# Big-expert gated MLP: the three precision passes of w1 and w3 accumulate in one PSUM range, and Silu and the gating product read PSUM directly

A Trainium2 kernel in raw Bass, reviewed for correctness before it was run.

## The reference

~~~python
import math
import jax
import jax.numpy as jnp
from jax import lax
import numpy as np
D_MODEL = 1024
BATCH = 1
SEQ = 256
DEPTH = 2
DEC_BATCH = 8
DEC_SEQ = 1
PAST_LEN = 256
PAGE_SIZE = 128
N_HEADS = 16
HEAD_DIM = D_MODEL // N_HEADS
MOBA_BLOCK = 256
MOBA_TOPK = 3
QUERY_CHUNK = 64
CONV_WIDTH = 31
D_FF = 2816
N_EXPERTS = 8
MOE_TOPK = 2
D_FF_EXPERT = 3584
EXPERT_GROUP = 128
N_ATTN_LAYERS = (DEPTH + 1) // 2
N_CONV_LAYERS = DEPTH // 2
LN_EPS = 1e-5
DEEPNORM_ALPHA = (2 * DEPTH) ** 0.25
DEEPNORM_BETA = (8 * DEPTH) ** -0.25
kernel_name = 'moba_conformer_moe_decoder_step'
def _layernorm(x, g, b):
    xf = x.astype(jnp.float32)
    mu = jnp.mean(xf, axis=-1, keepdims=True)
    var = jnp.mean(jnp.square(xf - mu), axis=-1, keepdims=True)
    y = (xf - mu) * lax.rsqrt(var + LN_EPS) * g.astype(jnp.float32) + b.astype(jnp.float32)
    return y.astype(x.dtype)
def _adaln(c, w, b):
    m = (jax.nn.silu(c) @ w + b).reshape(c.shape[0], 6, 1, D_MODEL)
    return [m[:, k] for k in range(6)]
def _modulate(x, shift, scale):
    return x * (1 + scale) + shift
def _alibi_slopes():
    return 2.0 ** (-8.0 * jnp.arange(1, N_HEADS + 1, dtype=jnp.float32) / N_HEADS)
def _qkv(h, w_qkv):
    n, t, _ = h.shape
    qkv = (h @ w_qkv).reshape(n, t, 3, N_HEADS, HEAD_DIM)
    return qkv[:, :, 0], qkv[:, :, 1], qkv[:, :, 2]
def _moba_core(q, qpos, k_seq, v_seq):
    nq = q.shape[0]
    seq_len = k_seq.shape[0]
    nb = -(-seq_len // MOBA_BLOCK)
    pad = nb * MOBA_BLOCK - seq_len
    kb = jnp.pad(k_seq, ((0, pad), (0, 0), (0, 0))).reshape(nb, MOBA_BLOCK, N_HEADS, HEAD_DIM).transpose(2, 0, 1, 3)
    vb = jnp.pad(v_seq, ((0, pad), (0, 0), (0, 0))).reshape(nb, MOBA_BLOCK, N_HEADS, HEAD_DIM).transpose(2, 0, 1, 3)
    kmean = jnp.mean(kb, axis=2, dtype=jnp.float32)
    own = qpos // MOBA_BLOCK
    gate = jnp.einsum('qhd,hnd->qhn', q.astype(jnp.float32), kmean)
    fully_past = jnp.arange(nb)[None, None, :] < own[:, None, None]
    gate = jnp.where(fully_past, gate, -jnp.inf)
    kk = min(MOBA_TOPK, nb)
    _, top = lax.top_k(gate, kk)
    sel_ok = jnp.broadcast_to(jnp.arange(kk)[None, None, :] < own[:, None, None], (nq, N_HEADS, kk))
    blocks = jnp.concatenate([top, jnp.broadcast_to(own[:, None, None], (nq, N_HEADS, 1)).astype(top.dtype)], axis=-1)
    blk_ok = jnp.concatenate([sel_ok, jnp.ones((nq, N_HEADS, 1), dtype=bool)], axis=-1)
    hidx = jnp.arange(N_HEADS)[None, :, None]
    kg = kb[hidx, blocks]
    vg = vb[hidx, blocks]
    kpos = blocks[..., None] * MOBA_BLOCK + jnp.arange(MOBA_BLOCK)
    dist = qpos[:, None, None, None] - kpos
    ok = blk_ok[..., None] & (dist >= 0)
    s = jnp.einsum('qhd,qhjkd->qhjk', q, kg, preferred_element_type=jnp.float32) * (HEAD_DIM ** -0.5)
    s = s - _alibi_slopes()[None, :, None, None] * dist.astype(jnp.float32)
    s = jnp.where(ok, s, -jnp.inf)
    p = jax.nn.softmax(s.reshape(nq, N_HEADS, -1), axis=-1).reshape(s.shape)
    return jnp.einsum('qhjk,qhjkd->qhd', p.astype(vg.dtype), vg).astype(q.dtype)
def _moba_prompt(q, k, v):
    b, s = q.shape[:2]
    nc = s // QUERY_CHUNK
    q_items = q.reshape(b * nc, QUERY_CHUNK, N_HEADS, HEAD_DIM)
    pos_items = jnp.tile(jnp.arange(s, dtype=jnp.int32).reshape(nc, QUERY_CHUNK), (b, 1))
    b_items = jnp.repeat(jnp.arange(b, dtype=jnp.int32), nc)
    out = lax.map(lambda it: _moba_core(it[0], it[1], k[it[2]], v[it[2]]), (q_items, pos_items, b_items))
    return out.reshape(b, s, N_HEADS, HEAD_DIM)
def _moba_sample(q, k_new, v_new, cache_k, cache_v, layer, page_table):
    ds = q.shape[1]
    past_len = page_table.shape[1] * PAGE_SIZE
    qpos = past_len + jnp.arange(ds, dtype=jnp.int32)
    def one(it):
        qn, kn, vn, pt = it
        k_seq = jnp.concatenate([cache_k[layer, pt].reshape(past_len, N_HEADS, HEAD_DIM), kn.astype(cache_k.dtype)], axis=0)
        v_seq = jnp.concatenate([cache_v[layer, pt].reshape(past_len, N_HEADS, HEAD_DIM), vn.astype(cache_v.dtype)], axis=0)
        return _moba_core(qn, qpos, k_seq, v_seq)
    return lax.map(one, (q, k_new, v_new, page_table))
def _conv_module(h, hist, w_pw1, b_pw1, w_dw, b_dw, ln_gain, ln_bias, w_pw2, b_pw2):
    a, g = jnp.split(h @ w_pw1 + b_pw1, 2, axis=-1)
    u = a * jax.nn.sigmoid(g)
    up = jnp.concatenate([hist.astype(u.dtype), u], axis=1)
    y = lax.conv_general_dilated(up, w_dw[:, None, :].astype(u.dtype), (1,), 'VALID',
                                 dimension_numbers=('NWC', 'WIO', 'NWC'),
                                 feature_group_count=D_MODEL) + b_dw
    y = jax.nn.silu(_layernorm(y, ln_gain, ln_bias))
    return y @ w_pw2 + b_pw2, up[:, -(CONV_WIDTH - 1):]
def _swiglu(h, w1, w3, w2):
    return (jax.nn.silu(h @ w1) * (h @ w3)) @ w2
def _moe(h, w_router, b_router, w1, w3, w2):
    t, d = h.shape
    logits = (h @ w_router + b_router).astype(jnp.float32)
    top_l, top_e = lax.top_k(logits, MOE_TOPK)
    gates = jax.nn.softmax(top_l, axis=-1)
    n_assign = t * MOE_TOPK
    e_flat = top_e.reshape(-1)
    t_flat = jnp.repeat(jnp.arange(t, dtype=jnp.int32), MOE_TOPK)
    g_flat = gates.reshape(-1)
    order = jnp.argsort(e_flat)
    e_s, t_s, g_s = e_flat[order], t_flat[order], g_flat[order]
    counts = jnp.bincount(e_flat, length=N_EXPERTS)
    starts = jnp.cumsum(counts) - counts
    padded = (counts + EXPERT_GROUP - 1) // EXPERT_GROUP * EXPERT_GROUP
    pad_end = jnp.cumsum(padded)
    pad_start = pad_end - padded
    slot = pad_start[e_s] + jnp.arange(n_assign) - starts[e_s]
    n_grp = -(-n_assign // EXPERT_GROUP) + N_EXPERTS
    buf = jnp.zeros((n_grp * EXPERT_GROUP, d), h.dtype).at[slot].set(h[t_s])
    grp_e = jnp.minimum(jnp.searchsorted(pad_end, jnp.arange(n_grp) * EXPERT_GROUP, side='right'), N_EXPERTS - 1)
    def expert_group(args):
        xg, e = args
        return (jax.nn.silu(xg @ w1[e]) * (xg @ w3[e])) @ w2[e]
    out = lax.map(expert_group, (buf.reshape(n_grp, EXPERT_GROUP, d), grp_e)).reshape(-1, d)
    return jax.ops.segment_sum(out[slot] * g_s[:, None].astype(h.dtype), t_s, num_segments=t)
def setup_inputs(seed: int = 0) -> dict:
    key = jax.random.key(seed)
    ks = jax.random.split(key, 32)
    D = D_MODEL
    n_pages = PAST_LEN // PAGE_SIZE
    n_phys = (DEC_BATCH * n_pages * 5) // 4
    def nrm(k, shape, scale):
        return jax.random.normal(k, shape, jnp.float32) * scale
    page_table = jax.random.permutation(ks[5], n_phys)[: DEC_BATCH * n_pages].reshape(DEC_BATCH, n_pages).astype(jnp.int32)
    return {
        'x_prompt': nrm(ks[0], (BATCH, SEQ, D), 1.0),
        'x_sample': nrm(ks[1], (DEC_BATCH, DEC_SEQ, D), 1.0),
        'cache_k': nrm(ks[2], (N_ATTN_LAYERS, n_phys, PAGE_SIZE, N_HEADS, HEAD_DIM), 1.0),
        'cache_v': nrm(ks[3], (N_ATTN_LAYERS, n_phys, PAGE_SIZE, N_HEADS, HEAD_DIM), 1.0),
        'state_conv': nrm(ks[4], (N_CONV_LAYERS, DEC_BATCH, CONV_WIDTH - 1, D), 0.5),
        'page_table': page_table,
        'c_prompt': nrm(ks[6], (BATCH, D), 1.0),
        'c_sample': nrm(ks[7], (DEC_BATCH, D), 1.0),
        'ada_w': nrm(ks[8], (DEPTH, D, 6 * D), 0.5 * D ** -0.5),
        'ada_b': nrm(ks[9], (DEPTH, 6 * D), 0.02),
        'ln_g': 1.0 + nrm(ks[10], (DEPTH, 2, D), 0.02),
        'ln_b': nrm(ks[11], (DEPTH, 2, D), 0.02),
        'attn_w_qkv': nrm(ks[12], (N_ATTN_LAYERS, D, 3 * D), D ** -0.5),
        'attn_w_o': nrm(ks[13], (N_ATTN_LAYERS, D, D), DEEPNORM_BETA * D ** -0.5),
        'conv_w_pw1': nrm(ks[14], (N_CONV_LAYERS, D, 2 * D), D ** -0.5),
        'conv_b_pw1': nrm(ks[15], (N_CONV_LAYERS, 2 * D), 0.02),
        'conv_w_dw': nrm(ks[16], (N_CONV_LAYERS, CONV_WIDTH, D), CONV_WIDTH ** -0.5),
        'conv_b_dw': nrm(ks[17], (N_CONV_LAYERS, D), 0.02),
        'conv_ln_g': 1.0 + nrm(ks[18], (N_CONV_LAYERS, D), 0.02),
        'conv_ln_b': nrm(ks[19], (N_CONV_LAYERS, D), 0.02),
        'conv_w_pw2': nrm(ks[20], (N_CONV_LAYERS, D, D), DEEPNORM_BETA * D ** -0.5),
        'conv_b_pw2': nrm(ks[21], (N_CONV_LAYERS, D), 0.02),
        'ffn_w1': nrm(ks[22], (N_ATTN_LAYERS, D, D_FF), D ** -0.5),
        'ffn_w3': nrm(ks[23], (N_ATTN_LAYERS, D, D_FF), D ** -0.5),
        'ffn_w2': nrm(ks[24], (N_ATTN_LAYERS, D_FF, D), DEEPNORM_BETA * D_FF ** -0.5),
        'moe_w_router': nrm(ks[25], (N_CONV_LAYERS, D, N_EXPERTS), D ** -0.5),
        'moe_b_router': nrm(ks[26], (N_CONV_LAYERS, N_EXPERTS), 0.01),
        'moe_w1': nrm(ks[27], (N_CONV_LAYERS, N_EXPERTS, D, D_FF_EXPERT), D ** -0.5),
        'moe_w3': nrm(ks[28], (N_CONV_LAYERS, N_EXPERTS, D, D_FF_EXPERT), D ** -0.5),
        'moe_w2': nrm(ks[29], (N_CONV_LAYERS, N_EXPERTS, D_FF_EXPERT, D), DEEPNORM_BETA * D_FF_EXPERT ** -0.5),
    }
def reference(x_prompt, x_sample, cache_k, cache_v, state_conv, page_table, c_prompt, c_sample,
              ada_w, ada_b, ln_g, ln_b, attn_w_qkv, attn_w_o,
              conv_w_pw1, conv_b_pw1, conv_w_dw, conv_b_dw, conv_ln_g, conv_ln_b, conv_w_pw2, conv_b_pw2,
              ffn_w1, ffn_w3, ffn_w2, moe_w_router, moe_b_router, moe_w1, moe_w3, moe_w2):
    b, s, d = x_prompt.shape
    db, ds, _ = x_sample.shape
    yp, ys = x_prompt, x_sample
    kp_l, vp_l, ks_l, vs_l, cp_l, cs_l = [], [], [], [], [], []
    for i in range(DEPTH):
        j = i // 2
        shm_p, scm_p, gm_p, shf_p, scf_p, gf_p = _adaln(c_prompt, ada_w[i], ada_b[i])
        shm_s, scm_s, gm_s, shf_s, scf_s, gf_s = _adaln(c_sample, ada_w[i], ada_b[i])
        hp = _modulate(yp, shm_p, scm_p)
        hs = _modulate(ys, shm_s, scm_s)
        if i % 2 == 0:
            qp, kp, vp = _qkv(hp, attn_w_qkv[j])
            qs, kq, vq = _qkv(hs, attn_w_qkv[j])
            mp = _moba_prompt(qp, kp, vp).reshape(b, s, d) @ attn_w_o[j]
            ms = _moba_sample(qs, kq, vq, cache_k, cache_v, j, page_table).reshape(db, ds, d) @ attn_w_o[j]
            kp_l.append(kp)
            vp_l.append(vp)
            ks_l.append(kq)
            vs_l.append(vq)
        else:
            conv_args = (conv_w_pw1[j], conv_b_pw1[j], conv_w_dw[j], conv_b_dw[j],
                         conv_ln_g[j], conv_ln_b[j], conv_w_pw2[j], conv_b_pw2[j])
            mp, cp = _conv_module(hp, jnp.zeros((b, CONV_WIDTH - 1, d), hp.dtype), *conv_args)
            ms, cs = _conv_module(hs, state_conv[j], *conv_args)
            cp_l.append(cp)
            cs_l.append(cs)
        yp = _layernorm(DEEPNORM_ALPHA * yp + (1 + gm_p) * mp, ln_g[i, 0], ln_b[i, 0])
        ys = _layernorm(DEEPNORM_ALPHA * ys + (1 + gm_s) * ms, ln_g[i, 0], ln_b[i, 0])
        hp = _modulate(yp, shf_p, scf_p)
        hs = _modulate(ys, shf_s, scf_s)
        if i % 2 == 0:
            fp = _swiglu(hp, ffn_w1[j], ffn_w3[j], ffn_w2[j])
            fs = _swiglu(hs, ffn_w1[j], ffn_w3[j], ffn_w2[j])
        else:
            fp = _moe(hp.reshape(b * s, d), moe_w_router[j], moe_b_router[j], moe_w1[j], moe_w3[j], moe_w2[j]).reshape(b, s, d)
            fs = _moe(hs.reshape(db * ds, d), moe_w_router[j], moe_b_router[j], moe_w1[j], moe_w3[j], moe_w2[j]).reshape(db, ds, d)
        yp = _layernorm(DEEPNORM_ALPHA * yp + (1 + gf_p) * fp, ln_g[i, 1], ln_b[i, 1])
        ys = _layernorm(DEEPNORM_ALPHA * ys + (1 + gf_s) * fs, ln_g[i, 1], ln_b[i, 1])
    return (yp, ys, jnp.stack(kp_l), jnp.stack(vp_l), jnp.stack(ks_l), jnp.stack(vs_l), jnp.stack(cp_l), jnp.stack(cs_l))
_drawn_inputs = setup_inputs
def setup_inputs(seed=0):
    import zlib
    import numpy as np
    out = dict(_drawn_inputs(seed))
    spreads = {}
    factors = {'conv_b_pw1': 2.754,
     'conv_b_dw': 2.699,
     'conv_ln_g': 13.896,
     'conv_ln_b': 26.953,
     'conv_b_pw2': 3.435,
     'moe_b_router': 10.621}
    for name, (base, spread) in spreads.items():
        noise = np.random.default_rng([zlib.crc32(name.encode()), seed]).standard_normal(out[name].shape)
        drawn = base * np.exp(spread * noise) if base else spread * noise
        out[name] = jnp.asarray(drawn.astype(out[name].dtype))
    for name, factor in factors.items():
        out[name] = (out[name] * factor).astype(out[name].dtype)
    return out
~~~

## The kernel before

This version passed the check below.

Parts that the change does not touch are left out, as marked.

~~~python
from contextlib import ExitStack
import concourse.bass as bass
from concourse import mybir
F32 = mybir.dt.float32
F32R = mybir.dt.float32r
I32 = mybir.dt.int32
U32 = mybir.dt.uint32
ALU = mybir.AluOpType
ACT = mybir.ActivationFunctionType
AX = mybir.AxisListType
P = 128
D = 1024
KC = D // P
TP = 256
NS = 8
T = TP + NS
TILES = ((0, 128), (128, 128), (256, NS))
H, HD = 16, 64
PAST = 256
PAGES = PAST // P
CW = 31
FF = 2816
FM = FF // P
NE = 8
FE = 3584
SMALL = 64
COLUMNS = 3 * NE
MAX_SMALL = NE
MAX_LARGE = 2 * T // (SMALL + 1)
LIST = MAX_SMALL + MAX_LARGE + 2
PE_TAPS = 13
DIAGS = 12
ALPHA = float(4.0 ** 0.25)
EPS = 1e-5
MASKED = -1e30
RING = 7
SLOTW = 2048
UNITS = 2
UW = SLOTW // UNITS
SPLITS = 4
AHEAD = SPLITS // UNITS
TURN = 2
PARTS = 4
NBANK = 6
PRM_LNG, PRM_LNB, PRM_PW1, PRM_BDW, PRM_CLG, PRM_CLB, PRM_PW2, PRM_DW = 96, 128, 160, 176, 184, 192, 200, 256
CHUNKS = ((0, 2), (2, 2), (4, 2), (6, 1))
NCH = len(CHUNKS)
WBUF = 3
# ... lines 49 to 57 left out
EXPERT_SLOTS = expert_slots()
ES = len(EXPERT_SLOTS)
LAST_W1 = [EXPERT_SLOTS.index(("w1", p, 2 * CHUNKS[p][1] - 1)) for p in range(NCH)]
LAST_W3 = [EXPERT_SLOTS.index(("w3", p, 2 * CHUNKS[p][1] - 1)) for p in range(NCH)]
TURN_AT = [n + 2 for n in LAST_W3]
TURN_HALVES = {n + b: (p, b) for p, n in enumerate(TURN_AT[:-1]) for b in range(2)}
ROWS_AT_SMALL = (ES - 7, ES - 6)
Y_AT = (2, 5)
FIRST_ROWS_AT, FIRST_COLS_AT = 4, 6
GATE_AT, GATE_ROWS_AT, NEXT_AT, GATHER_AT = 10, 24, 24, ES - 5
BIG = (208, 176)
WIDE = max(BIG)
FIXED = 1 + len(BIG)
GROUPS = FE // 256
BEHIND = 2
# ... lines 73 to 83 left out
BIG_SLOTS = big_slots()
assert len(BIG_SLOTS) == ES
Y_BIG_AT = (1, 3)
BIG_GATE_AT, BIG_NEXT_AT = 10, 13
TAIL = ES - BEHIND - 1
def build(nc, x_prompt, x_sample, cache_k, cache_v, state_conv, page_table, c_prompt, c_sample,
# ... lines 90 to 94 left out
    with ctx:
        def sb(name, shape, dt=F32, at=ctx):
            return at.enter_context(nc.sbuf_tensor(name, shape, dt))
        sems = {}
        def ev(name):
            if name not in sems:
                sems[name] = ctx.enter_context(nc.semaphore(name))
# ... lines 102 to 137 left out
        banks = ctx.enter_context(nc.psum_tensor("banks", [P, 8, 512], F32))
# ... lines 139 to 151 left out
        A = carve(0)
# ... lines 153 to 175 left out
        PD = std[0:NS, 0:P]
# ... lines 177 to 187 left out
        B = carve(0)
        sg = B(2 * T).rearrange("p (i t) -> p i t", i=2)
        gm = B(2 * T).rearrange("p (i t) -> p i t", i=2)
        C = carve(0)
        st_rows = C(2 * D).rearrange("p (i n) -> p i n", i=2)
        _ = C(KC * T - 2 * D)
# ... lines 194 to 209 left out
        x_s = sb("x_s", [P, KC, 2, SMALL], F32R, at=moe)
        x_all = sb("x_all", [P, KC * 2 * WIDE], F32R, at=moe)
        x_m = x_all[:, 0:2 * KC * P].rearrange("p (s k n) -> p s k n", s=2, k=KC)
        x_big = [x_all[:, 0:KC * 2 * w].rearrange("p (k n) -> p k n", k=KC) for w in BIG]
        g_buf = sb("g_buf", [P, 2, SLOTW], F32R, at=moe)
        h_rows = sb("h_rows", [P, 2, 1024], at=moe)
        g_cols = roots[:, 0:512]
        sel_s = sb("sel_s", [P, 3, 3 * SMALL], F32R, at=moe)
        sel_m = sb("sel_m", [P, 3, WIDE], F32R, at=moe)
        joint = cT_sb[:, 0:SMALL]
        iota_twice = cT_sb[:, SMALL:SMALL + P]
        iota_slot = sb("iota_slot", [P, WIDE], at=moe)
        big_key = sb("big_key", [P, NE], at=moe)
        big_top = sb("big_top", [P, 8], at=moe)
# ... lines 224 to 250 left out
        place = sb("place", [P, COLUMNS], at=moe)
        rows_flat = h_rows[:, :, :].rearrange("p b n -> p (b n)")
        at_place, at_value = (rows_flat[:, i * LIST * COLUMNS:(i + 1) * LIST * COLUMNS].rearrange("p (i c) -> p i c", i=LIST) for i in range(2))
        big_terms = [rows_flat[:, 1024 + 64 * i:1024 + 64 * i + 2 * 3 * NE].rearrange("p (b i e) -> p b i e", b=2, i=3) for i in range(3)]
        n_items = sb("n_items", [P, 4], I32, at=moe)
        column_of = sb("column_of", [P, LIST], I32, at=moe)
        expert_of = sb("expert_of", [P, LIST], I32, at=moe)
        list_f = sb("list_f", [P, 2, LIST], at=moe)
        h_tok_hi = [h_hi[:, :, :].rearrange("p c t -> p (c t)")[:, i * D:(i + 1) * D] for i in range(2)]
        h_tok_lo = [h_lo[:, :, :].rearrange("p c t -> p (c t)")[:, i * D:(i + 1) * D] for i in range(2)]
        h_tok_hi.append(sb("h_tok_hi2", [P, D], F32R, at=moe)[:, :])
        h_tok_lo.append(sb("h_tok_lo2", [P, D], F32R, at=moe)[:, :])
        hflat = hT[:, :, :].rearrange("p c t -> p (c t)")
        out_sb = hflat[:, 0:D]
        gsel_t = hflat[:, D:D + 384].rearrange("p (i n) -> p i n", i=3)
        gs = hflat[:, D + 384:D + 384 + T]
        gs_second = hflat[:, D + 384 + T:D + 384 + 2 * T]
        out_second = arow_sb[:, :, :].rearrange("p i n -> p (i n)")
        big_part = [rows_flat[:, 2 * WIDE * i:2 * WIDE * (i + 1)] for i in range(4)]
        gsel_second = rows_flat[:, 8 * WIDE:8 * WIDE + 3 * 96].rearrange("p (i n) -> p i n", i=3)
        g_flat = g_buf[:, :, :].rearrange("p b n -> p (b n)")
        y_rows = [ring[:, i, 0:D] for i in range(3)]
        moe.close()
        stream = []
        w_qkv, w_o = attn_w_qkv[0], attn_w_o[0]
        def block(name, w, c0, k0=0, kn=KC, split=True):
            src = w[k0 * P:(k0 + kn) * P, c0:c0 + 256].rearrange("(k p) n -> p k n", p=P)
            stream.append((name, [(0, kn * 256, kn, src, None)], "split" if split else "pe"))
        def ada(layer, j):
            for half in range(2):
                src = ada_w[layer][half * 512:(half + 1) * 512, j * 512:(j + 1) * 512].rearrange("(k p) n -> p k n", p=P)
                stream.append((("ada", layer, j, half), [(0, SLOTW, 4, src, None)], "pe"))
        def pages(name, cache, n, consumer):
            stream.append((name, [(g * D, D, 1, cache, (n, g)) for g in range(PAGES)], consumer))
# ... lines 285 to 290 left out
        KV = [4 + i // 2 + 4 * (i % 2) for i in range(KC)]
# ... lines 292 to 299 left out
        PAGES_AT = ((0, 1), (2, 3), (4,), (5,), (6,), (7,), (), ())
# ... lines 301 to 332 left out
        NPRE = len(stream)
# ... lines 334 to 337 left out
        split_no = {name: q for q, name in enumerate(splits)}
        used = {}
        freed = {}
        for n, (_n, loads, _who) in enumerate(stream):
# ... lines 342 to 379 left out
        def y_bank(k):
            return banks[:, 4 + k % 4, 0:T]
        def big_parts(b):
            return [part[:, 0:2 * BIG[b]].rearrange("p (m n) -> p m n", m=2) for part in big_part]
        def big_g(b, j):
            w = BIG[b]
# ... lines 386 to 411 left out
        def _(pe):
# ... lines 413 to 641 left out
            for e in range(2):
                for n in range(e, NS, 2):
                    wait_slot(pe, ("V", n))
                for half in range(2):
                    for g in range(PAGES):
                        for q in range(4):
                            V = ring[:, index[("V", 2 * q + e)] % RING, :].rearrange("p (g d) -> p g d", g=PAGES)
# ... lines 649 to 788 left out
            def cols_large(d):
                for n in range(2):
# ... lines 791 to 793 left out
                    mm.then_inc(ev("large_x_filled"), 1)
            def gather(width, chunks, at):
                for k in chunks:
                    for s, h in enumerate((h_tok_hi, h_tok_lo)):
# ... lines 798 to 848 left out
            def unit(w, v, n, x_passes, g_passes):
# ... lines 850 to 852 left out
                hi, lo = w_unit(n)
                if kind == "w2":
                    if part == 0:
                        pe.wait_ge(ev("moe_g_lo_ready"), NCH * v + p + 1)
                    last = 2 * wide - 1
                    for t in (2 * part, 2 * part + 1):
                        for b in range(2):
                            c = slice((t % 2) * 1024 + b * 512, (t % 2) * 1024 + (b + 1) * 512)
                            for i, (g, y) in enumerate(g_passes(p, t, hi[:, c], lo[:, c])):
                                mm = pe.matmul(out_b[:, b, :], g, y, start=(p == 0 and t == 0 and i == 0),
                                               stop=(p == NCH - 1 and t == 2 * last + 1 and i == len(g_passes(p, t, hi, lo)) - 1),
                                               skip_group_check=True)
                else:
                    bk = h1_b if kind == "w1" else h3_b
                    width = 512 * wide
                    each = SLOTW // width
                    for kk in range(each):
                        k = each * part + kk
                        for b in range(wide):
                            c = slice(kk * width + b * 512, kk * width + (b + 1) * 512)
                            for i, (x, y) in enumerate(x_passes(k, hi[:, c], lo[:, c])):
                                mm = pe.matmul(bk[:, b, :], x, y, start=(k == 0 and i == 0),
                                               stop=(k == KC - 1 and i == len(x_passes(k, hi, lo)) - 1), skip_group_check=True)
                mm.then_inc(ev("moe_units_used"), 1)
            def x_small(k, hi, lo):
                x = x_s[:, k, :, :].rearrange("p s n -> p (s n)")
                return (x, hi), (x, lo)
            def g_small(p, t, hi, lo):
                g = g_buf[:, p % 2, t * P:(t + 1) * P]
                return (g, hi), (g, lo)
            def x_large(k, hi, lo):
                return (x_m[:, 0, k, :], hi), (x_m[:, 0, k, :], lo), (x_m[:, 1, k, :], hi)
            def g_large(p, t, hi, lo):
                g, g_low = g_buf[:, p % 2, t * P:(t + 1) * P], g_buf[:, p % 2, 1024 + t * P:1024 + (t + 1) * P]
                return (g, hi), (g, lo), (g_low, hi)
            def small(q, w, v, first=False):
                for n in range(ES):
                    if n == 0:
# ... lines 891 to 895 left out
                    unit(w, v, n, x_small, g_small)
                    if first and n == FIRST_ROWS_AT:
                        gather_big(0, 0, 4)
                    if first and n == FIRST_COLS_AT:
                        gather_big(0, 1, 4)
                    if n in Y_AT and not first:
                        y_part(w - 1, Y_AT.index(n), second_rows(-1), len(BIG))
                    if n == TURN_AT[0]:
# ... lines 904 to 949 left out
            def big_unit(b, w, n, between=None):
                kind, j = BIG_SLOTS[n]
                width = BIG[b]
                count = GROUPS * b + j
                pe.wait_ge(ev("moe_lo_ready"), ES * w + n + 1)
                hi, lo = w_unit(n)
                if kind == "w2":
                    pe.wait_ge(ev("big_g_lo_ready"), count + 1)
                    if j == 0:
                        pe.wait_ge(ev("moe_y_added"), 4 * w)
                    g = big_g(b, j)
                    def rows_of_first(t, h):
                        c = slice(t * D + h * 512, t * D + (h + 1) * 512)
                        first, first_low = g[:, t, 0:P], g[:, t, 2 * width - P:2 * width]
                        for i, (x, y) in enumerate(((first, hi), (first, lo), (first_low, hi))):
                            mm = pe.matmul(banks[:, 4 + h, :], x, y[:, c], start=(j == 0 and t == 0 and i == 0),
                                           stop=(j == GROUPS - 1 and t == 1 and i == 2), skip_group_check=True)
                        return mm
                    def rows_of_second(t, h):
                        c = slice(t * D + h * 512, t * D + (h + 1) * 512)
                        rows = second_rows(b)
                        if rows > width - P:
                            passes = ((g[:, t, P:P + rows], hi), (g[:, t, P:P + rows], lo))
                        else:
                            second, second_low = g[:, t, P:width], g[:, t, width:width + rows]
                            passes = ((second, hi), (second, lo), (second_low, hi))
                        for i, (x, y) in enumerate(passes):
                            mm = pe.matmul(banks[0:rows, 6 + h, :], x, y[:, c], start=(j == 0 and t == 0 and i == 0),
                                           stop=(j == GROUPS - 1 and t == 1 and i == len(passes) - 1), skip_group_check=True)
                        return mm
                    for t in range(2):
                        for h in range(2):
                            mm = rows_of_second(t, h)
                    if j == GROUPS - 1:
                        mm.then_inc(ev("big_second_filled"), 1)
                    for t in range(2):
                        if t == 1 and between is not None:
                            between()
                        for h in range(2):
                            mm = rows_of_first(t, h)
                else:
                    at = 0 if kind == "w1" else 2
                    if j:
                        pe.wait_ge(ev("big_h1_kept" if kind == "w1" else "big_h3_kept"), count)
                    hi, lo = (x.rearrange("p (k n) -> p k n", k=KC) for x in (hi, lo))
                    for m in range(2):
                        c = slice(m * P, (m + 1) * P)
                        for k in range(KC):
                            pe.matmul(banks[:, at + m, 0:2 * width], hi[:, k, c], x_big[b][:, k, :],
                                      start=(k == 0), stop=False, skip_group_check=True)
                            mm = pe.matmul(banks[:, at + m, 0:width], lo[:, k, c], x_big[b][:, k, 0:width],
                                           start=False, stop=(k == KC - 1), skip_group_check=True)
                mm.then_inc(ev("moe_units_used"), 1)
            def big_gate_rows(b, w):
                rows = second_rows(b)
                pe.wait_ge(ev("moe_gsel_ready"), w + 1)
                for i, (t0, tn) in enumerate(TILES):
                    pe.transpose(banks[:, 0, t0:t0 + tn], gsel_t[0:tn, i, :], ident[0:tn, 0:tn])
                for i, (t0, tn) in enumerate(TILES):
                    mm = pe.transpose(banks[0:rows, 1, t0:t0 + tn], gsel_second[0:tn, i, 0:rows], ident[0:tn, 0:tn])
                mm.then_inc(ev("moe_gs_filled"), 1)
            def big(b, w):
                last = b == len(BIG) - 1
                for n in range(ES):
                    if n == 0:
                        pe.wait_ge(ev("big_x_ready"), 2 * b + 2)
                        if b == 0:
                            pe.wait_ge(ev("small_x_ready"), 2)
                        else:
                            pe.wait_ge(ev("moe_gs_kept"), w)
                    if n == ES - 1 and not last:
                        def between():
                            pe.wait_ge(ev("big_x_ready"), 2 * b + 4)
                            big_gate_rows(b, w)
                        big_unit(b, w, n, between)
                    else:
                        big_unit(b, w, n)
                    if n in Y_BIG_AT:
                        y_part(w - 1, Y_BIG_AT.index(n), second_rows(b - 1) if b else 0, b)
                    if n == TAIL:
                        pe.wait_ge(ev("big_h1_kept"), GROUPS * (b + 1))
                        pe.wait_ge(ev("big_h3_kept"), GROUPS * (b + 1))
                        if last:
                            gather_large()
                        else:
                            gather_big(b + 1, 0, 0)
                    if n == TAIL + 1:
                        if last:
                            pe.wait_ge(ev("large_x_ready"), 2)
                            big_gate_rows(b, w)
                        else:
                            gather_big(b + 1, 1, 0)
            rows_small(0)
            cols_small(0)
            def fixed():
                small(0, 0, 0, first=True)
                for b in range(len(BIG)):
# ... lines 1047 to 1059 left out
        def _(act):
# ... lines 1061 to 1064 left out
            def free(name):
                act.wait_ge(psum_drained, where[name] + 1)
            def norm(i, z, s, beside=(), weighted=False):
                for part in range(PARTS):
                    c = slice(part * KC // PARTS, (part + 1) * KC // PARTS)
# ... lines 1070 to 1114 left out
            act.wait_ge(ev("c_loaded"), 32)
            act.activation(c_rows, c_rows, ACT.Silu).then_inc(ev("silu_c_ready"), 1)
            split(("qkv", 0))
            for half in range(2):
# ... lines 1119 to 1174 left out
            for j in range(FF // 256):
                for m in range(2):
                    if j:
                        free((("f3", j - 1), m))
                    bk = see((("f1", j), m))
                    act.activation(sg[:, m, :], bk[:, 0:T], ACT.Silu).then_inc(ev("silu_ready"), 1)
                split_behind(("f1", j))
                for m in range(2):
# ... lines 1183 to 1223 left out
            norm(2, ydw, sq)
            act.activation(warm[:, 0:1], eps_t[:, 0:1], ACT.Silu)
            def conv_high(p):
                act.wait_ge(ev("conv_silu_ready"), 2 * p + 2)
                act.copy(h_hi[:, 2 * p:2 * p + 2, :], hT[:, 2 * p:2 * p + 2, :]).then_inc(ev("p2_x_hi_ready"), 1)
            for p in range(4):
                act.wait_ge(ev("conv_normed"), p + 1)
                for c in (2 * p, 2 * p + 1):
                    act.activation(hT[:, c, :], ydw[:, c, :], ACT.Silu, scale=prm[:, PRM_CLG + c:PRM_CLG + c + 1],
                                   bias=prm[:, PRM_CLB + c:PRM_CLB + c + 1]).then_inc(ev("conv_silu_ready"), 1)
                if p:
# ... lines 1235 to 1243 left out
            def cast(w, n):
                act.wait_ge(slot_sem[pos_of(n)], w * (16 * ES // RING) + moe_loaded(n))
                act.wait_ge(ev("moe_units_used"), ES * w + n + 1)
                act.copy(w_unit(n)[0], ring[:, pos_of(n), :]).then_inc(ev("moe_hi_ready"), 1)
            act.wait_ge(ev("u_stored"), 32)
# ... lines 1249 to 1270 left out
            def keep_big(b, part, first_bank):
                width = 2 * BIG[b]
                act.wait_ge(ev("big_x_filled"), 2 * b + part + 1)
                act.copy(x_big[b][:, 4 * part:4 * part + 4, :], banks[:, first_bank:first_bank + 4, 0:width]).then_inc(ev("big_x_ready"), 1)
            def keep_out(w):
                act.wait_ge(ev("moe_units_used"), ES * w + WBUF + ES)
                act.copy(out_sb, flat(out_b)).then_inc(ev("moe_out_kept"), 1)
            def used(w, n):
                act.wait_ge(ev("moe_units_used"), ES * w + WBUF + n + 1)
            def small(q, w, v, first=False):
                for n in range(ES):
                    if not first or n >= WBUF:
                        cast(w, n)
                    if n == WBUF - 1 and not first:
                        keep_out(w - 1)
                    if first and n == FIRST_ROWS_AT + WBUF:
                        keep_big(0, 0, 4)
                    if first and n == FIRST_COLS_AT + WBUF:
                        keep_big(0, 1, 4)
                    for p, (j, wide) in enumerate(CHUNKS):
                        if n == LAST_W1[p] + WBUF:
                            used(w, LAST_W1[p])
                            if not first or p:
                                act.wait_ge(ev("moe_gT_filled"), 2 * (NCH * v + p))
                            act.copy(h_rows[:, 0, 0:512 * wide], flat(h1_b)[:, 0:512 * wide]).then_inc(ev("moe_h1_kept"), 1)
                        if n == LAST_W3[p] + WBUF:
                            used(w, LAST_W3[p])
                            act.copy(h_rows[:, 1, 0:512 * wide], flat(h3_b)[:, 0:512 * wide]).then_inc(ev("moe_h3_kept"), 1)
                        if n == TURN_AT[p] + WBUF:
                            act.wait_ge(ev("moe_gT_filled"), 2 * (NCH * v + p) + 1)
                            if p == NCH - 1:
                                keep_rows_small(q + 1)
                            act.activation(g_cols[:, 0:256 * wide], t_b[:, 0, 0:256 * wide], ACT.Silu).then_inc(ev("moe_silu_ready"), 1)
                        if n == min(TURN_AT[p] + WBUF + 2, ES - 2):
                            act.wait_ge(ev("moe_g_ready"), NCH * q + p + 1)
# ... lines 1306 to 1309 left out
            def large(d, w, v):
                for n in range(ES):
                    cast(w, n)
                    if n == WBUF - 1:
                        keep_out(w - 1)
                    for p, (j, wide) in enumerate(CHUNKS):
                        if n == LAST_W1[p] + WBUF:
                            used(w, LAST_W1[p])
                            act.wait_ge(ev("moe_gT_filled"), 2 * (NCH * v + p))
                            act.activation(h_rows[:, 0, 0:512 * wide], flat(h1_b)[:, 0:512 * wide], ACT.Silu).then_inc(ev("moe_h1_kept"), 1)
                        if n == TURN_AT[p] + WBUF:
                            act.wait_ge(ev("moe_gT_filled"), 2 * (NCH * v + p) + 2)
                            act.copy(g_buf[:, p % 2, 0:512 * wide], flat(t_b)[:, 0:512 * wide]).then_inc(ev("moe_g_hi_ready"), 1)
                            if p == NCH - 1:
                                keep_rows_large(d)
                keep_large(d)
            def big(b, w):
                last = b == len(BIG) - 1
                width = BIG[b]
                summed, lit, _linear, product = big_parts(b)
                for n in range(ES):
                    if b == 0 or n >= WBUF:
                        cast(w, n)
                    if n == WBUF - 1:
                        keep_out(w - 1)
                    kind, j = BIG_SLOTS[n - WBUF] if n >= WBUF else ("", 0)
                    if kind == "w1":
                        act.wait_ge(ev("big_h1_kept"), GROUPS * b + j + 1)
                        act.activation(lit, summed, ACT.Silu).then_inc(ev("big_silu_ready"), 1)
                    if kind == "w3":
                        act.wait_ge(ev("big_g_ready"), GROUPS * b + j + 1)
                        act.copy(big_g(b, j)[:, :, 0:width], product).then_inc(ev("big_g_hi_ready"), 1)
                if last:
                    act.wait_ge(ev("large_rows_filled"), 2)
                    x = banks[:, 0:2, :].rearrange("p b (c s n) -> p (b c) s n", c=2, s=2)
                    act.copy(x_m[:, :, 0:4, :].rearrange("p s k n -> p k s n"), x).then_inc(ev("large_x_ready"), 1)
                else:
                    cast(w + 1, 0)
                    keep_big(b + 1, 1, 0)
                    cast(w + 1, 1)
                    cast(w + 1, 2)
            for n in range(WBUF):
                cast(0, n)
            keep_rows_small(0)
# ... lines 1354 to 1365 left out
        def _(dve):
# ... lines 1367 to 1582 left out
            def sample_scores(c):
                name = ("K", c)
                wait_slot(dve, name)
                K = ring[:, index[name] % RING, :].rearrange("p (g d) -> p g d", g=PAGES)
# ... lines 1587 to 1827 left out
            def lower(w, n):
                dve.wait_ge(ev("moe_hi_ready"), ES * w + n + 1)
                hi, lo = w_unit(n)
                dve.tensor_tensor(lo, ring[:, pos_of(n), :], hi.bitcast(F32), ALU.subtract).then_inc(ev("moe_lo_ready"), 1)
            dve.wait_ge(ev("u_stored"), 32)
            step(dve.memset(logit[:, :, :], 0.0))
# ... lines 1834 to 1912 left out
            settle()
            step(dve.tensor_reduce(big_rank[:, :, :], big_terms[0], AX.X, ALU.add))
            step(dve.tensor_reduce(big_gate[:, :, :], big_terms[1], AX.X, ALU.add))
            step(dve.tensor_reduce(big_id[:, :], big_terms[2][:, :, 0, :], AX.X, ALU.add))
            step(dve.scalar_tensor_tensor(big_off[:, :], big_oh[:, 1, :], float(BIG[1]), big_off[:, :], ALU.mult, ALU.add))
            settle()
# ... lines 1919 to 1962 left out
            for k, value in ((0, column_v), (1, expert_v)):
                step(dve.tensor_tensor(at_value[:, :, :], at_place[:, :, :],
                                       value[:, :].unsqueeze(1).to_broadcast([P, LIST, COLUMNS]), ALU.mult))
                settle()
                step(dve.tensor_reduce(list_f[:, k, :], at_value[:, :, :], AX.X, ALU.add))
                settle()
            step(dve.tensor_copy(column_of[:, :], list_f[:, 0, :]))
# ... lines 1970 to 1973 left out
                c = dve.value_load(column_of[0:1, bass.ds(q - 1, 1)], min_val=0, max_val=COLUMNS - 1)
                dve.tensor_copy(rank_c[:, :], rank_w[:, :, bass.ds(c, 1)].rearrange("p i o -> p (i o)")).then_inc(small_step, 1)
                dve.wait_ge(small_step, 2 * q + 1)
                for i in range(3):
                    last = dve.tensor_scalar(sel_s[:, i, :], iota_mid[:, :], rank_c[:, i:i + 1], None, ALU.is_equal)
                last.then_inc(ev("small_sel_ready"), 1)
            def large_column(d):
                return dve.value_load(column_of[0:1, bass.ds(first_large + d, 1)], min_val=0, max_val=COLUMNS - 1)
            def select_large(d):
                c = large_column(d)
                dve.tensor_copy(rank_m[:, :], rank_w[:, :, bass.ds(c, 1)].rearrange("p i o -> p (i o)")).then_inc(ev("moe_large_step"), 1)
                dve.wait_ge(ev("moe_large_step"), 2 * d + 1)
                for i in range(3):
                    last = dve.tensor_scalar(sel_m[:, i, 0:P], iota_slot[:, 0:P], rank_m[:, i:i + 1], None, ALU.is_equal)
                last.then_inc(ev("large_sel_ready"), 1)
            def halves_of(bank, width):
                return banks[:, bank:bank + 2, 0:2 * width].rearrange("p b (s n) -> p b n s", s=2)
            def select_big(b):
                if b:
                    dve.wait_ge(ev("big_x_filled"), 2 * b)
                for i in range(3):
                    last = dve.tensor_scalar(sel_m[:, i, 0:BIG[b]], iota_slot[:, 0:BIG[b]], big_rank[:, b, i:i + 1], None, ALU.is_equal)
                last.then_inc(ev("big_sel_ready"), 1)
            def gated_big(b, w):
                dve.wait_ge(ev("moe_gs_filled"), w)
                rows = BIG[b] - P
                copies = second_rows(b) // rows
                for i in range(3):
                    dve.tensor_scalar(gsel_t[:, i, :], iota_slot[:, 0:P], big_rank[:, b, i:i + 1], big_gate[:, b, i:i + 1], ALU.is_equal, ALU.mult)
                    for c in range(copies):
                        last = dve.tensor_scalar(gsel_second[:, i, c * rows:(c + 1) * rows], iota_slot[:, P:BIG[b]], big_rank[:, b, i:i + 1],
                                                 big_gate[:, b, i:i + 1], ALU.is_equal, ALU.mult)
# ... lines 2006 to 2026 left out
            def keep_gates(w):
                dve.wait_ge(ev("moe_gs_filled"), w + 1)
                dve.tensor_copy(gs, banks[:, 7, 0:T]).then_inc(ev("moe_gs_kept"), 1)
            def small(q, w, v, first=False):
                for n in range(ES):
                    if not first or n >= WBUF:
                        lower(w, n)
                    if not first and n in (Y_AT[0] + WBUF, Y_AT[1] + WBUF):
                        add_y(w - 1, (n - WBUF) // Y_AT[1])
                        if n == Y_AT[1] + WBUF:
# ... lines 2037 to 2063 left out
            def large(d, w, v):
                for n in range(ES):
# ... lines 2066 to 2081 left out
                        dve.wait_ge(ev("large_rows_filled"), 2 * d + 2)
                        select_large(d + 1)
                    for p, (j, wide) in enumerate(CHUNKS):
                        rows = h_rows[:, 0, 0:512 * wide]
                        if n == LAST_W3[p] + WBUF:
                            dve.wait_ge(ev("moe_units_used"), ES * w + WBUF + LAST_W3[p] + 1)
                            dve.wait_ge(ev("moe_h1_kept"), NCH * v + p + 1)
                            dve.tensor_tensor(rows, rows, flat(h3_b)[:, 0:512 * wide], ALU.mult).then_inc(ev("moe_h3_kept"), 1)
                        if n == min(TURN_AT[p] + WBUF + 1, ES - 2):
                            dve.wait_ge(ev("moe_g_hi_ready"), NCH * v + p + 1)
                            dve.tensor_tensor(g_buf[:, p % 2, 1024:1024 + 512 * wide], flat(t_b)[:, 0:512 * wide],
                                              g_buf[:, p % 2, 0:512 * wide].bitcast(F32), ALU.subtract).then_inc(ev("moe_g_lo_ready"), 1)
            def big(b, w):
                last = b == len(BIG) - 1
                width = BIG[b]
                summed, lit, linear, product = big_parts(b)
                for n in range(ES):
                    kind, j = BIG_SLOTS[n - WBUF] if n >= WBUF else ("", 0)
                    count = GROUPS * b + j + 1
                    if kind == "w1":
                        dve.wait_ge(ev("moe_units_used"), ES * w + n + 1)
                        dve.tensor_reduce(summed, halves_of(0, width), AX.X, ALU.add).then_inc(ev("big_h1_kept"), 1)
                    if kind == "w3":
                        dve.wait_ge(ev("moe_units_used"), ES * w + n + 1)
                        dve.tensor_reduce(linear, halves_of(2, width), AX.X, ALU.add).then_inc(ev("big_h3_kept"), 1)
                        dve.wait_ge(ev("big_h3_kept"), count)
                        dve.wait_ge(ev("big_silu_ready"), count)
                        dve.tensor_tensor(product, lit, linear, ALU.mult).then_inc(ev("big_g_ready"), 1)
                    if b == 0 or n >= WBUF:
                        lower(w, n)
                    if kind == "w3":
                        dve.wait_ge(ev("big_g_hi_ready"), count)
                        g = big_g(b, j)
                        dve.tensor_tensor(g[:, :, width:2 * width - P], product[:, :, P:width], g[:, :, P:width].bitcast(F32), ALU.subtract)
                        dve.tensor_tensor(g[:, :, 2 * width - P:2 * width], product[:, :, 0:P], g[:, :, 0:P].bitcast(F32), ALU.subtract)\
                           .then_inc(ev("big_g_lo_ready"), 1)
                    if n in (Y_BIG_AT[0] + WBUF, Y_BIG_AT[1] + WBUF):
                        add_y(w - 1, (n - WBUF) // Y_BIG_AT[1])
                    if n == BIG_GATE_AT:
                        gated_big(b, w)
                    if n == BIG_NEXT_AT:
                        if last:
                            dve.wait_ge(ev("big_x_filled"), 2 * len(BIG))
# ... lines 2125 to 2133 left out
                else:
                    dve.wait_ge(ev("big_x_filled"), 2 * b + 3)
                    dve.tensor_copy(x_big[b + 1][:, 0:4, :], banks[:, 0:4, 0:2 * BIG[b + 1]]).then_inc(ev("big_x_ready"), 1)
                    lower(w + 1, 0)
                    lower(w + 1, 1)
# ... lines 2139 to 2166 left out
        def _(sp):
            sp.dma_start(c_rows[0:1, :], c_prompt).then_inc(ev("c_loaded"), 16)
            sp.dma_start(c_rows[1:9, :], c_sample).then_inc(ev("c_loaded"), 16)
            def stream_loads(n):
                _name, loads, _who = stream[n]
                for at, width, kn, src, _page in loads:
                    dst = ring[:, n % RING, at:at + width].rearrange("p (k n) -> p k n", k=kn)
                    sp.dma_start(dst, src).then_inc(slot_sem[n % RING], 16)
            stream_loads(0)
# ... lines 2176 to 2192 left out
            def ring_free(n):
                if n >= RING:
# ... lines 2195 to 2199 left out
                    else:
                        sp.wait_ge(*used[n - RING])
            phys_of = {}
            for n, (_name, loads, _who) in enumerate(stream):
# ... lines 2204 to 2209 left out
                ring_free(n)
                for at, width, kn, src, page in loads:
                    if page is None:
                        dst = ring[:, n % RING, at:at + width].rearrange("p (k n) -> p k n", k=kn)
                    else:
                        seq, g = page
# ... lines 2216 to 2219 left out
                        phys = phys_of[seq, g]
                        dst = ring[:, n % RING, at:at + width]
                        src = src[bass.ds(phys, 1)].rearrange("o s h d -> (o s) (h d)")
                    sp.dma_start(dst, src).then_inc(slot_sem[n % RING], 16)
            def expert_load(e, s):
                kind, p, part = EXPERT_SLOTS[s]
                j, wide = CHUNKS[p]
                if kind == "w2":
                    f0 = j * 512 + part * 256
                    src = moe_w2[0][bass.ds(e, 1), f0:f0 + 256, :].rearrange("o (k p) n -> p (o k) n", p=P)
                else:
                    w = moe_w1 if kind == "w1" else moe_w3
                    rows = SLOTW // (512 * wide) * P
                    src = w[0][bass.ds(e, 1), part * rows:(part + 1) * rows, j * 512:(j + wide) * 512].rearrange("o (k p) n -> p (o k) n", p=P)
# ... lines 2234 to 2345 left out
_INS = ['x_prompt', 'x_sample', 'cache_k', 'cache_v', 'state_conv', 'page_table', 'c_prompt', 'c_sample',
# ... lines 2347 to 2349 left out
_OUTS = [((1, TP, D), 'float32'), ((NS, 1, D), 'float32'),
# ... lines 2351 to 2353 left out
def kernel(**inputs):
# ... lines 2355 to 2360 left out
    for name in _INS:
        a = _np.ascontiguousarray(inputs[name])
        arrays[f"in_{name}_dram"] = a
        args.append(nc.dram_tensor(f"in_{name}_dram", a.shape, _mybir.dt.from_np(a.dtype), kind="ExternalInput").ap())
    for i, (shape, dtype) in enumerate(_OUTS):
        dt = _mybir.dt.from_np(_np.dtype(dtype))
        args.append(nc.dram_tensor(f"out_{i}_dram", shape, dt, kind="ExternalOutput").ap())
# ... lines 2368 to 2371 left out
~~~

## The change

The big-expert path used to run the high weights over `[x | x_low]` and the low weights over `x`, leaving two column halves that VectorE summed into SBUF before the activation. The new version accumulates all three passes into the same `width` columns of each bank, so no summing step remains. ScalarE applies Silu straight from banks 0 and 1, and VectorE multiplies the result by banks 2 and 3. The `big_h1_kept` and `big_h3_kept` handshakes go away, and `big_silu_ready` and `big_g_ready` release the banks instead.

~~~diff
--- before.py
+++ after.py
@@ -265,9 +265,9 @@
         gsel_t = hflat[:, D:D + 384].rearrange("p (i n) -> p i n", i=3)
         gs = hflat[:, D + 384:D + 384 + T]
         gs_second = hflat[:, D + 384 + T:D + 384 + 2 * T]
         out_second = arow_sb[:, :, :].rearrange("p i n -> p (i n)")
-        big_part = [rows_flat[:, 2 * WIDE * i:2 * WIDE * (i + 1)] for i in range(4)]
+        big_part = [rows_flat[:, 2 * WIDE * i:2 * WIDE * (i + 1)] for i in (1, 3)]
         gsel_second = rows_flat[:, 8 * WIDE:8 * WIDE + 3 * 96].rearrange("p (i n) -> p i n", i=3)
         g_flat = g_buf[:, :, :].rearrange("p b n -> p (b n)")
         y_rows = [ring[:, i, 0:D] for i in range(3)]
         moe.close()
@@ -989,17 +989,17 @@
                             mm = rows_of_first(t, h)
                 else:
                     at = 0 if kind == "w1" else 2
                     if j:
-                        pe.wait_ge(ev("big_h1_kept" if kind == "w1" else "big_h3_kept"), count)
+                        pe.wait_ge(ev("big_silu_ready" if kind == "w1" else "big_g_ready"), count)
                     hi, lo = (x.rearrange("p (k n) -> p k n", k=KC) for x in (hi, lo))
                     for m in range(2):
                         c = slice(m * P, (m + 1) * P)
                         for k in range(KC):
-                            pe.matmul(banks[:, at + m, 0:2 * width], hi[:, k, c], x_big[b][:, k, :],
-                                      start=(k == 0), stop=False, skip_group_check=True)
-                            mm = pe.matmul(banks[:, at + m, 0:width], lo[:, k, c], x_big[b][:, k, 0:width],
-                                           start=False, stop=(k == KC - 1), skip_group_check=True)
+                            x, x_low = x_big[b][:, k, 0:width], x_big[b][:, k, width:2 * width]
+                            for i, (y, z) in enumerate(((hi, x), (lo, x), (hi, x_low))):
+                                mm = pe.matmul(banks[:, at + m, 0:width], y[:, k, c], z, start=(k == 0 and i == 0),
+                                               stop=(k == KC - 1 and i == 2))
                 mm.then_inc(ev("moe_units_used"), 1)
             def big_gate_rows(b, w):
                 rows = second_rows(b)
                 pe.wait_ge(ev("moe_gsel_ready"), w + 1)
@@ -1026,10 +1026,10 @@
                         big_unit(b, w, n)
                     if n in Y_BIG_AT:
                         y_part(w - 1, Y_BIG_AT.index(n), second_rows(b - 1) if b else 0, b)
                     if n == TAIL:
-                        pe.wait_ge(ev("big_h1_kept"), GROUPS * (b + 1))
-                        pe.wait_ge(ev("big_h3_kept"), GROUPS * (b + 1))
+                        pe.wait_ge(ev("big_silu_ready"), GROUPS * (b + 1))
+                        pe.wait_ge(ev("big_g_ready"), GROUPS * (b + 1))
                         if last:
                             gather_large()
                         else:
                             gather_big(b + 1, 0, 0)
@@ -1325,18 +1325,20 @@
                 keep_large(d)
             def big(b, w):
                 last = b == len(BIG) - 1
                 width = BIG[b]
-                summed, lit, _linear, product = big_parts(b)
+                lit, product = big_parts(b)
                 for n in range(ES):
                     if b == 0 or n >= WBUF:
                         cast(w, n)
                     if n == WBUF - 1:
                         keep_out(w - 1)
                     kind, j = BIG_SLOTS[n - WBUF] if n >= WBUF else ("", 0)
                     if kind == "w1":
-                        act.wait_ge(ev("big_h1_kept"), GROUPS * b + j + 1)
-                        act.activation(lit, summed, ACT.Silu).then_inc(ev("big_silu_ready"), 1)
+                        used(w, n - WBUF)
+                        if j:
+                            act.wait_ge(ev("big_g_ready"), GROUPS * b + j)
+                        act.activation(lit, banks[:, 0:2, 0:width], ACT.Silu).then_inc(ev("big_silu_ready"), 1)
                     if kind == "w3":
                         act.wait_ge(ev("big_g_ready"), GROUPS * b + j + 1)
                         act.copy(big_g(b, j)[:, :, 0:width], product).then_inc(ev("big_g_hi_ready"), 1)
                 if last:
@@ -1985,10 +1987,8 @@
                 dve.wait_ge(ev("moe_large_step"), 2 * d + 1)
                 for i in range(3):
                     last = dve.tensor_scalar(sel_m[:, i, 0:P], iota_slot[:, 0:P], rank_m[:, i:i + 1], None, ALU.is_equal)
                 last.then_inc(ev("large_sel_ready"), 1)
-            def halves_of(bank, width):
-                return banks[:, bank:bank + 2, 0:2 * width].rearrange("p b (s n) -> p b n s", s=2)
             def select_big(b):
                 if b:
                     dve.wait_ge(ev("big_x_filled"), 2 * b)
                 for i in range(3):
@@ -2093,21 +2093,16 @@
                                               g_buf[:, p % 2, 0:512 * wide].bitcast(F32), ALU.subtract).then_inc(ev("moe_g_lo_ready"), 1)
             def big(b, w):
                 last = b == len(BIG) - 1
                 width = BIG[b]
-                summed, lit, linear, product = big_parts(b)
+                lit, product = big_parts(b)
                 for n in range(ES):
                     kind, j = BIG_SLOTS[n - WBUF] if n >= WBUF else ("", 0)
                     count = GROUPS * b + j + 1
-                    if kind == "w1":
-                        dve.wait_ge(ev("moe_units_used"), ES * w + n + 1)
-                        dve.tensor_reduce(summed, halves_of(0, width), AX.X, ALU.add).then_inc(ev("big_h1_kept"), 1)
                     if kind == "w3":
                         dve.wait_ge(ev("moe_units_used"), ES * w + n + 1)
-                        dve.tensor_reduce(linear, halves_of(2, width), AX.X, ALU.add).then_inc(ev("big_h3_kept"), 1)
-                        dve.wait_ge(ev("big_h3_kept"), count)
                         dve.wait_ge(ev("big_silu_ready"), count)
-                        dve.tensor_tensor(product, lit, linear, ALU.mult).then_inc(ev("big_g_ready"), 1)
+                        dve.tensor_tensor(product, lit, banks[:, 2:4, 0:width], ALU.mult).then_inc(ev("big_g_ready"), 1)
                     if b == 0 or n >= WBUF:
                         lower(w, n)
                     if kind == "w3":
                         dve.wait_ge(ev("big_g_hi_ready"), count)
~~~

## The check

The check is the build for the chip, then a run in the instruction-level simulator with its race detector on. The run must end, and the outputs must be finite and agree with the reference within bounds. The ways it can end:

A. it passes
B. a data race: two accesses to the same memory (SBUF, PSUM or DRAM) that nothing orders, a PSUM bank conflict among them
C. a semaphore race: a wait that different increments can meet, or an increment or clear that is not ordered with a wait and can change what the wait sees
D. deadlock or hang: instructions wait on each other for ever, whether the build finds the cycle, the simulator stops, or the run times out
E. NaN or inf turns up in an output or on the way
F. wrong values: finite, but they differ from the reference by more than the check allows
G. a read of memory that was never written or still holds another tile's data, or an access out of bounds
H. the build refuses the kernel: no space, an operand or instruction that the hardware rules do not allow, or a check of the builder such as low-precision accumulation
I. the chip stops the program with an error

## The review, before the run

**Arithmetic.** Before, half 0 held hi·x + lo·x, half 1 held hi·x_low, and VectorE added them. Now `((hi, x), (lo, x), (hi, x_low))` adds the same three products into `banks[:, at + m, 0:width]`. The old `"p b (s n) -> p b n s"` view confirms that `x_low` sits in columns `width:2 * width`. Only fp32 summation order changes.

**Accumulation group.** Each bank has one start (k=0, i=0), one stop (k=7, i=2) and one constant region. Bank `at` finishes before bank `at + 1` starts. Under the Trainium skill's PSUM page, the starting matmul clears the bank's written bits and the other 23 add. Dropping `skip_group_check=True` suits such a group. It would fail only if an earlier group were left open in banks 0–3, and the visible h1/h3 groups all stop.

**Banks 0 and 1.** PE writes them. ScalarE reads after `used(w, n - WBUF)`, which is ES·w+n+1, exactly the count after that unit. PE's next w1 waits `big_silu_ready >= GROUPS*b + j`, the increment of Silu j-1.

**Banks 2 and 3.** VectorE reads after `moe_units_used >= ES*w + n + 1`. PE's next w3 waits `big_g_ready >= GROUPS*b + j`, incremented by the product that reads those banks.

At `TAIL`, PE waits for both semaphores at 14(b+1) before a gather reuses banks 0–3. For j=0 the protection is the unchanged `big_x_ready`, `small_x_ready` and `moe_gs_kept` waits. Silu and PE's w3 use different banks, as do the product and PE's next w1.

**`lit`.** ScalarE writes and VectorE reads after `big_silu_ready >= count`. Overwriting waits for `big_g_ready >= GROUPS*b + j`. At b=1, j=0 that wait is skipped, but ScalarE passed `big_g_ready >= 14` at the last w3 of b=0. On first use, PE's small-expert reads of `h_rows` precede big unit 0, which `used` covers.

**`product`.** VectorE writes, ScalarE copies, and VectorE waits `big_g_hi_ready >= count` in the same step, before the next product.

**Offsets.** `for i in (1, 3)` keeps `lit` at 416 and `product` at 1248, ending at 1664 where `gsel_second` begins. The list now has two entries and both unpackings take two.

**Deadlock.** ES is 42. The visible constants imply w1 at slots 0, 2, 4, 7, …, 37, w3 at 1, 3, 5, 8, …, 38, and the last w2 units at 39–41.
- PE slot 2 needs Silu 0, made at ScalarE n=3, which needs only unit 0.
- PE slot 3 needs product 0, made at VectorE n=4 before `lower(w, 4)`, which needs unit 1 and Silu 0.
- PE slot 4 needs Silu 1 at ScalarE n=5, which needs unit 2 and product 0.
- At the tail after unit 39, PE needs product 13 at VectorE n=41. That needs unit 38 and Silu 13 at ScalarE n=40, whose `cast(w, 40)` needs unit 37.

No chain returns to PE's pending unit. ScalarE's new `big_g_ready` wait repeats one already passed at w3 j-1.

**Lost transitive order.** VectorE no longer waits on `moe_units_used` at w1 steps. `lower` still follows PE through `moe_hi_ready`, because `cast` waits for the same count.

**Semaphores.** In the visible code, `big_silu_ready` is incremented only by ScalarE, `big_g_ready` only by VectorE and `moe_units_used` only by PE.

**Operands.** The product has one PSUM input, within the limit of one on the PSUM page. Shapes are `[P, 2, width]` throughout. Widths 208 and 176 were already used by the low-weight pass. GpSimd is not involved.

**Least trust.** The unseen code could still use `halves_of`, the removed semaphores or the four-way `big_part`, or leave a group open that the restored check notices. All visible uses are converted consistently.

A 0.87, B 0.03, C 0.01, D 0.03, E 0.005, F 0.015, G 0.01, H 0.025, I 0.005

Forecast: A

## The result

The version failed with a data race.

~~~text
RaceCondition: Single-core race (core 0)
WRITE(h_rows) without proper synchronization with prior op READ(h_rows) which is DVE instruction #982, but this WRITE is only synchronized with DVE instructions through #980.
Prior Instruction I-14712 : DVE TensorTensor wait:S[big_g_hi_ready]>=1 out=[dt.float32r@g_buf_set+208:[[4096, 128], [416, 2], [1, 80]]] in=[dt.float32@h_rows_set+1376:[[2048, 128], [208, 2], [1, 80]], dt.float32@g_buf_set+128:[[4096, 128], [416, 2], [1, 80]]] op=AluOpType.subtract 
Current Instruction I-14721 : DVE TensorTensor wait:S[big_silu_ready]>=2 out=[dt.float32@h_rows_set+1248:[[2048, 128], [1, 416]]] in=[dt.float32@h_rows_set+416:[[2048, 128], [1, 416]], dt.float32@banks_set+1024:[[4096, 128], [512, 2], [1, 208]]] op=AluOpType.mult  update:S[big_g_ready]++1
~~~

## The repair

A later version passed the same check. Against the failing version:

~~~diff
--- before.py
+++ after.py
@@ -2095,18 +2095,20 @@
                 last = b == len(BIG) - 1
                 width = BIG[b]
                 lit, product = big_parts(b)
                 for n in range(ES):
                     kind, j = BIG_SLOTS[n - WBUF] if n >= WBUF else ("", 0)
                     count = GROUPS * b + j + 1
                     if kind == "w3":
                         dve.wait_ge(ev("moe_units_used"), ES * w + n + 1)
                         dve.wait_ge(ev("big_silu_ready"), count)
+                        if count > 1:
+                            dve.wait_ge(ev("big_g_lo_ready"), count - 1)
                         dve.tensor_tensor(product, lit, banks[:, 2:4, 0:width], ALU.mult).then_inc(ev("big_g_ready"), 1)
                     if b == 0 or n >= WBUF:
                         lower(w, n)
                     if kind == "w3":
                         dve.wait_ge(ev("big_g_hi_ready"), count)
                         g = big_g(b, j)
                         dve.tensor_tensor(g[:, :, width:2 * width - P], product[:, :, P:width], g[:, :, P:width].bitcast(F32), ALU.subtract)
                         dve.tensor_tensor(g[:, :, 2 * width - P:2 * width], product[:, :, 0:P], g[:, :, 0:P].bitcast(F32), ALU.subtract)\
                            .then_inc(ev("big_g_lo_ready"), 1)
~~~

## Why

**The colliding accesses.** The tool names two VectorE instructions.

- The prior one reads `h_rows_set+1376` and writes `g_buf_set+208`, waiting for `big_g_hi_ready` >= 1. `product` starts at 2·208·3 = 1248, and 1376 is 1248 + P. This is the first low-part subtract, `dve.tensor_tensor(g[:, :, width:2 * width - P], product[:, :, P:width], ...)`. Count 1 means b=0, j=0.
- The current one writes `h_rows_set+1248`, 416 columns, waiting for `big_silu_ready` >= 2. This is `dve.tensor_tensor(product, lit, banks[:, 2:4, 0:width], ALU.mult)` at count 2, so b=0, j=1.

The write covers columns 1248–1663. The earlier subtract read 1376–1455 and 1584–1663. It is a write after a read on one engine, and the detector does not count program order on VectorE as an ordering.

**What VectorE knows at the second product.** One w3 step issues the product, then `lower(w, n)`, then the two subtracts. Counting back from #982, #981 is the `lower` and #980 is the first product, if the numbers run consecutively over these printed lines. That agrees with "through #980".

- `big_silu_ready` >= 2 comes from Silu 1, which waited for `big_g_ready` >= 1, the first product.
- `moe_units_used` comes from PE's w3 unit for j=1, which also waited for `big_g_ready` >= 1.

Neither path passes the subtracts. Their only increment is `big_g_lo_ready`, on the second subtract, and the next product's chain does not include it. In the printed code PE waits for it only in w2 units, which run behind.

**What ordered them before.** The removed `tensor_reduce(linear, ...)` was issued after the previous group's subtracts. The removed `dve.wait_ge(ev("big_h3_kept"), count)` waited for that reduce. It was written for `linear`, yet it also told VectorE that everything through that reduce had finished, the old readers of `product` included. A second path ran from the w1 reduce through `big_h1_kept` and Silu to `big_silu_ready`. The change cut both and added no replacement for `product`.

**The repair.** It adds `if count > 1:` and `dve.wait_ge(ev("big_g_lo_ready"), count - 1)` before the product. In the printed code only the second subtract of each group increments that semaphore, so reaching count - 1 means that subtract has finished. The detector's "through" bookkeeping then includes the first subtract too.

The guard skips only the first product, which has no predecessor. At b=1, j=0 the wait is for 14, the last group of b=0. It cannot deadlock, since the increment belongs to an instruction earlier in the same queue. This is a real ordering edge on the buffer in question, not a suppression. The repair has no other change, and the later version passed.

**Not settled.** The message names one conflict. The second subtract of group 0 and most of the later groups that a product of the same `b` follows look equally exposed, but no run shows them. `big_slots` and `add_y` are not printed, so the exact spacing of the steps is inferred.

## On a chip

Probably only the checker objects. The Trainium skill's VectorE page says that the next Vector op does not start until the pipe has emptied, though it adds that one that is not held starts earlier; its measured same-engine hazard is a read after a write that one intervening op removes; here an earlier read meets a later write, with at least the second subtract between them. No page measures this direction, so harm is not excluded.

## The review in hindsight

The step that went wrong reads: "`product`. VectorE writes, ScalarE copies, and VectorE waits `big_g_hi_ready >= count` in the same step, before the next product." It treats ScalarE's copy as the only reader of `product`. That wait stands before VectorE's two subtracts, and both read `product` after it. Nothing in the step asked what orders those reads against the next write, so program order on VectorE was taken as enough.

The printed code argued against that. The removed line `dve.wait_ge(ev("big_h3_kept"), count)` made VectorE wait for its own reduce, and `select_large` waits for `moe_large_step` right after its own copy. Both are reads after a write, and there the kernel does not count its own issue order as synchronization.

The paragraph "Lost transitive order" asked the right question but applied it only to the dropped `moe_units_used` wait at w1 steps. Asking what else the two deleted handshakes had ordered leads to `product`: its last readers increment only `big_g_lo_ready`, and for group 0 no path from there reaches the next product of the same `b`. The bank, `lit`, offset and deadlock reasoning is not contradicted by the run or the repair. B was given 0.03.

## What to carry to other kernels

When a change deletes an instruction together with the wait on it, list everything that wait ordered, not only the buffer it was written for. Under this detector a wait on a later VectorE instruction's increment also covered the earlier reads and writes of that engine; do not extend that to DMAs or to an increment on a nop. For each buffer that is reused, list every reader, those on the writer's own engine included, and find a semaphore path or an explicit drain between each of them and the next write. Under this race detector, program order on VectorE is not such a path.
